# A change to a kernel

A Trainium2 kernel in raw Bass. Each change is traced through the code before it is run; then its result is given, and at the end why.

## The inputs

From the reference program:

~~~python
D_MODEL = 1024
BATCH = 1
SEQ = 256
DEPTH = 2
CHUNK = 64
N_A_LAYERS = DEPTH // 2
N_B_LAYERS = DEPTH - N_A_LAYERS
SSM_EXPAND = 2
D_INNER = SSM_EXPAND * D_MODEL
SSM_HEAD_DIM = 64
SSM_HEADS = D_INNER // SSM_HEAD_DIM
SSM_GROUPS = 8
SSM_HEADS_PER_GROUP = SSM_HEADS // SSM_GROUPS
D_STATE = 128
D_CONV = 4
CONV_DIM = D_INNER + 2 * SSM_GROUPS * D_STATE
D_IN_PROJ = 2 * D_INNER + 2 * SSM_GROUPS * D_STATE + SSM_HEADS
DT_MIN = 1e-3
DT_MAX = 1e-1
SB_HEADS = 16
SB_HEAD_DIM = D_MODEL // SB_HEADS
SB_WIDTH = SB_HEADS * SB_HEAD_DIM
Q_BLOCK = 128
D_FF = 4 * D_MODEL
DEEPNORM_ALPHA = (2 * DEPTH) ** 0.25
DEEPNORM_BETA = (8 * DEPTH) ** -0.25
LN_EPS = 1e-5
RMS_EPS = 1e-5
DEPTH_2 = 1
H_A = 8
HD_A = 64
W_A = H_A * HD_A
MOBA_BLOCK = 256
MOBA_TOPK = 3
Q_CHUNK = 64
NUM_BUCKETS = 32
MAX_EXACT = NUM_BUCKETS // 2
MAX_DISTANCE = 128
H_B = 4
HD_B = 128
W_B = H_B * HD_B
CONV_K = 4
DN_CHUNK = 64
N_GROUPS = 4
EXPERTS_PER_GROUP = 8
TOPK_IN_GROUP = 2
D_FF_EXPERT = 256
def setup_inputs(seed=0):
    out = dict(first_inputs(seed))
    for name, value in second_inputs(seed + 1).items():
        if name != "x":
            out[name + "_2"] = value
    return out
def setup_inputs(seed=0):
    import zlib
    import numpy as np
    out = dict(_drawn_inputs(seed))
    spreads = {}
    factors = {'ssm_conv_b': 3.473,
     'rel_bias_2': 3.225,
     'final_norm_w_2': 7.716,
     'norm1_w_2': 8.0,
     'norm2_w_2': 5.204,
     'b_mod_2': 3.135,
     'onorm_w_2': 8.0,
     'b_rg_2': 8.0,
     'b_re_2': 45.626}
    for name, (base, spread) in spreads.items():
        noise = np.random.default_rng([zlib.crc32(name.encode()), seed]).standard_normal(out[name].shape)
        drawn = base * np.exp(spread * noise) if base else spread * noise
        out[name] = jnp.asarray(drawn.astype(out[name].dtype))
    for name, factor in factors.items():
        out[name] = (out[name] * factor).astype(out[name].dtype)
    return out
~~~

## The kernel

This version passes the check below. Parts that the changes do not touch are left out, as marked.

~~~python
from contextlib import ExitStack
import concourse.bass as bass
from concourse import mybir
F32 = mybir.dt.float32
F32R = mybir.dt.float32r
ACT = mybir.ActivationFunctionType
ALU = mybir.AluOpType
AX_X = mybir.AxisListType.X
P = 128
T = 256
TT = T // P
D = 1024
KD = D // P
ALPHA = 4.0 ** 0.25
LN_EPS = 1e-5
RMS_EPS = 1e-5
EPS2 = 1e-6
NEG = -1e30
D_INNER = 2048
XT_TILES = D_INNER // P
GROUPS = 8
PAIRS = 16
CHUNKS = 16
SB_PAIRS = 8
EXPERTS = 32
H_A = 8
H_B = 4
UNIT = 2048
RING = 6
AHEAD = 4
COUNTS = [("in", 24), ("out", 8), ("mod0", 4), ("mlp0", 32), ("mod1", 4), ("k", 4), ("q", 4), ("v", 4), ("o", 4),
          ("mod2", 4), ("mlp1", 32), ("mod3", 4), ("qa", 2), ("ka", 2), ("va", 2), ("conv2", 6), ("zb", 2), ("gate", 8),
          ("mod4", 4), ("up_a", 2), ("up_b", 2), ("wout2", 4), ("mod5", 4), ("moe", 96)]
FIRST = {}
_n = 0
for _name, _count in COUNTS:
    FIRST[_name] = _n
    _n += _count
UNITS = _n
CONST = {}
_n = 0
for _name, _count in [("ident", 128), ("anti", 128), ("triu_ones", 256), ("mask_neg", 256), ("later", 128),
                      ("before", 128), ("rank", 8)]:
    CONST[_name] = (_n, _n + _count)
    _n += _count
CONST_W = _n
COLS = {}
_n = 0
for _name, _count in [("conv_w", 128), ("conv_b", 32), ("skip", 16), ("norm_w", 16), ("conv2_w", 48), ("c", 8)]:
    COLS[_name] = (_n, _n + _count)
    _n += _count
COLS_W = _n
ROWS = {}
_n = 0
for _name, _count in [("dt_bias", 32), ("a_log", 32), ("a_log2", 4), ("dt_bias2", 4), ("onorm", 128),
                      ("b_route", 36)]:
    ROWS[_name] = (_n, _n + _count)
    _n += _count
# ... lines 59 to 65 stand in the diff
    _down = 24 * ((_e - 1) // 8) + (3 * _n + 1 if _n else 23)
    MOE_ORDER += ([24 * _g + max(3 * _n - 1, 0), 24 * _g + max(3 * _n, 1)] if _e < 32 else []) + [_down]
COUNT = dict(COUNTS)
MLP_ORDER = [0, 1, 3, 2]
for _e in range(3, 16):
    MLP_ORDER += [2 * _e - 1, 2 * _e - 2]
MLP_ORDER += [30, 31]
STAGE = {"vkq": [("v", 0), ("v", 1), ("v", 2), ("k", 0), ("q", 0), ("v", 3)] + [(n, k) for k in range(1, 4) for n in ("k", "q")],
         "o": [("o", n) for n in (0, 2, 1, 3)],
         "moe": [("moe", n) for n in MOE_ORDER], "mlp0": [("mlp0", n) for n in MLP_ORDER],
         "mlp1": [("mlp1", n) for n in MLP_ORDER]}
STAGES_IN_ORDER = ("in", "out", "mlp0", "vkq", "o", "mlp1", "va", "zb", "qa", "ka", "conv2", "gate", "up_a", "up_b",
                   "wout2", "moe")
ORDER = [u for name in STAGES_IN_ORDER
         for u in (STAGE[name] if name in STAGE else [(name, n) for n in range(COUNT[name])])]
UNITS = len(ORDER)
PLACE = {u: p for p, u in enumerate(ORDER)}
def at(name, n=0):
    return PLACE[name, n]
def gate_up_at(e, half):
    g, n = divmod(e, 8)
    return at("moe", 24 * g + (half if n == 0 else 3 * n - 1 + half))
def down_at(e):
    g, n = divmod(e, 8)
    return at("moe", 24 * g + (3 * n + 4 if n < 7 else 23))
def gated_by(e, nt):
    return 2 + nt * e if e >= 0 else 0
CONV_HALVES = (1, 1, 2, 1, 1, 2, 1, 1)
CONV_IN_HEAD = {1: 1, 2: 2, 4: 3, 5: 4, 7: 5}
def up_at(m, e):
    return at(f"mlp{m}", max(2 * e - 1, 0))
def mlp_down_at(m, e):
    return at(f"mlp{m}", 2 * e + 2 if e < CHUNKS - 1 else 31)
def kq_at(i):
    return at(("k", "q")[i % 2], i // 2)
O_BANKS = ((5, 1), (0, 3))
DENSE = (4, 3)
def wait(eng, sem, value):
    if isinstance(value, int) and value <= 0:
        return
    eng.wait_ge(sem, value)
class Steps:
    def __init__(self, eng, sem):
        self.eng, self.sem, self.n = eng, sem, 0
    def __call__(self, instruction):
        self.n += 1
        instruction.then_inc(self.sem, 1)
        self.eng.wait_ge(self.sem, self.n)
def build(nc, x, weights, small, consts, levels, onehot, cols, rows, ln_rows, rms_rows, b_mod, rel_bias, out):
    with ExitStack() as ctx:
        def mem(name, kib, shape, dt=F32):
            return nc.alloc_sbuf_tensor_at(name, shape, dt, offset=16512 + int(kib * 1024))
        def sem(name):
            return ctx.enter_context(nc.semaphore(name))
        ctx.enter_context(nc.sbuf_tensor("arena", [P, 212800 // 4], F32))
        PS = ctx.enter_context(nc.psum_tensor("banks", [P, 8, 512], F32))
        table_dram = nc.dram_tensor("bias_table", (H_A, TABLE_W), F32)
        h_dram = nc.dram_tensor("h_rows", (T, D), F32)
        raw = [mem(f"raw{j}", 16 * j, [P, UNIT]) for j in range(RING)]
        lo = [mem(f"w_lo{j}", 16 * j, [P, UNIT], F32R) for j in range(RING)]
        hi = [mem(f"w_hi{j}", 16 * j + 8, [P, UNIT], F32R) for j in range(RING)]
        h = mem("h", 96, [P, TT, D])
        hTh = mem("hT_hi", 104, [P, KD, T], F32R)
        hTl = mem("hT_lo", 112, [P, KD, T], F32R)
        const = mem("const", 120, [P, CONST_W])
        col = mem("col", 124.25, [P, COLS_W])
        row = mem("row", 125.25, [P, ROWS_W])
        tiny = mem("tiny", 126.25, [P, 384])
        ln_row = mem("ln_gain_bias", 128, [P, 2, D])
        ident = const[:, slice(*CONST["ident"])]
        anti = const[:, slice(*CONST["anti"])]
        triu_ones = const[:, slice(*CONST["triu_ones"])]
        triu, ones = triu_ones[:, 0:128], triu_ones[:, 128:256]
        mask_neg = const[:, slice(*CONST["mask_neg"])]
        later = const[:, slice(*CONST["later"])]
        before = const[:, slice(*CONST["before"])]
        rank = const[:, slice(*CONST["rank"])]
        cc = {n: col[:, a:b] for n, (a, b) in COLS.items()}
        rr = {n: row[:, a:b] for n, (a, b) in ROWS.items()}
        stats = tiny[:, 0:24].rearrange("p (t c s) -> p t c s", t=2, c=2)
# ... lines 146 to 257 left out
        S = Signals()
        raw_ready = [S[f"raw_ready{j}"] for j in range(RING)]
        def bank(n, m=1):
# ... lines 261 to 282 left out
        def _(act):
# ... lines 284 to 290 left out
            def tr_high(r, n, bank):
                act.wait_ge(S["tr_done"], 4 * r + n + 1)
                A(hTh[:, 4 * (n % 2):4 * (n % 2) + 4, n // 2 * P:(n // 2 + 1) * P], tr_bank(n, bank), ACT.Copy
                  ).then_inc(S["tr_hi"], 1)
# ... lines 295 to 599 left out
            def group_high(g, half, bank=7):
                act.wait_ge(S["tr_done"], 28 + 2 * g + half + 1)
                A(hgh[g % 2][:, 4 * half:4 * half + 4, :], tr_bank(0, bank), ACT.Copy).then_inc(S["tr_hi"], 1)
# ... lines 603 to 642 left out
            with act.If(crowd <= CROWD):
# ... lines 644 to 650 left out
        def _(pe):
# ... lines 652 to 1129 left out
            pe.wait_ge(S["yb_lo"], 2)
            pe.wait_ge(S["gate_read"], 8)
            last_two(lambda n, t: tile_N(at("up_b", n), t, tiles(ybTh, ybTl), 0, 4,
                                         [[PS[:, 4 + 2 * n + b, :] for b in range(TT)]], True, True))
            def wout2_tile(n, t):
                pe.wait_ge(S["tr_lo"], 20 + 2 * t + n % 2 + 1)
                return tile_N(at("wout2", n), t, hT, 4 * (n % 2), 4, [[PS[:, 2 * (n // 2) + c, :] for c in range(TT)]],
                              n % 2 == 0, n % 2 == 1)
            to_T_tile(5, 0, mm_a, 20, 0)
            wout2_tile(0, 0)
            wout2_tile(1, 0)
            to_T_tile(5, 1, mm_a, 20, 0)
            wout2_tile(2, 0)
            wout2_tile(3, 0).then_inc(S["tile_done"], 1)
            for n in range(2):
                wout2_tile(n, 1).then_inc(S["unit_done"], 1)
            to_T_tile(6, 0, hn, 24, 0)
            for n in range(2, 4):
                wout2_tile(n, 1).then_inc(S["unit_done"], 1)
            def logits(t):
                pe.wait_ge(S["tr_lo"], 24 + 2 * t + 2)
                return small_tile(PS[:, 0, 64 * t:64 * t + 36], t, 40, 36)
            def dense(half, t):
                return tile_N(gate_up_at(0, half), t, hT, 4 * half, 4, [[PS[:, b, :] for b in DENSE]], half == 0,
                              half == 1)
            logits(0)
            dense(0, 0)
            to_T_tile(6, 1, hn, 24, 0)
            dense(1, 0)
            logits(1).then_inc(S["small_mm"], 1)
            dense(0, 1).then_inc(S["unit_done"], 1)
            dense(1, 1).then_inc(S["unit_done"], 1)
            pe.wait_ge(S["rt_done"], 1)
            oh = route[:, 0, :, 0:4]
            mm(PS[:, 2, 0:4], before, oh[:, 0, :], start=True, stop=True)
            mm(PS[:, 2, 4:8], ones, oh[:, 0, :], start=True, stop=False)
            mm(PS[:, 2, 4:8], before, oh[:, 1, :], start=False, stop=True)
            mm(PS[:, 2, 8:12], ones, oh[:, 0, :], start=True, stop=False)
            mm(PS[:, 2, 8:12], ones, oh[:, 1, :], start=False, stop=True).then_inc(S["small_mm"], 1)
            def gather_half(g, half, bank=7):
                for c in range(4):
                    for t in range(TT):
                        d = (4 * half + c) * P
                        last = mm(tr_bank(0, bank)[:, c, :], hn[:, t, d:d + P], gather[:, g, t, :],
                                  start=t == 0, stop=t == 1)
                last.then_inc(S["tr_done"], 1)
            pe.wait_ge(S["gather_ready"], 1)
            gather_half(0, 0)
            gather_half(0, 1, 0)
            def moe(nt):
                outs = [[PS[:, 3 + (c if nt == 1 else 2 * c + t), :] for t in range(nt)] for c in range(2)]
                def gate_up(e, half):
                    g = e // 8 % 2
                    unit_N(gate_up_at(e, half), tiles(hgh[g], hgl[g]) if nt == 1 else hT, 4 * half, 4,
                           [[PS[:, e % 2 if nt == 1 else t, :] for t in range(nt)]], half == 0, half == 1, nt)
                def transposes(e):
                    pe.wait_ge(S["gu_done"], gated_by(e, nt))
                    if e:
                        pe.wait_ge(S["act_lo"], 32 + e)
                    if nt == 1 and e == 0:
                        for c in range(2):
                            for t in range(TT):
                                last = mm(PS[:, 2, c * P:(c + 1) * P], ubuf[0][:, 256 * t + c * P:256 * t + (c + 1) * P],
                                          gather[:, 0, t, :], start=t == 0, stop=t == 1)
                        last.then_inc(S["e_tr"], 1)
                        return
                    for t in range(nt):
                        for c in range(2):
                            last = pe.transpose(PS[:, 2, (nt * c + t) * P:(nt * c + t + 1) * P],
                                                ubuf[e % 2][:, 256 * t + c * P:256 * t + (c + 1) * P], ident)
                    last.then_inc(S["e_tr"], 1)
                def down(e, start, stop):
                    pe.wait_ge(S["act_lo"], 32 + e + 1)
                    unit_N(down_at(e), tiles(eTh[e % 2], eTl[e % 2]), 0, 2, outs, start, stop, nt)
                def scatter_half(g, t):
                    wait(pe, S["sc_read"], 2 * g + t)
                    for c in range(2):
                        pe.wait_ge(S["yg_lo"], 2 * g + c + 1)
                        for n, part in enumerate((ygh, ygl)):
                            last = mm(PS[:, 5 + c, :], scatter[:, g, t * P:(t + 1) * P],
                                      part[:, 512 * c:512 * c + 512], start=n == 0, stop=n == 1)
                    last.then_inc(S["sc_mm"], 1)
                pe.wait_ge(S["mod_read"], 12)
                if nt == 1:
                    pe.wait_ge(S["gather_ready"], 2)
                    for g in range(4):
                        for t in range(TT):
                            last = mm(PS[:, 2, 8 * g:8 * g + 8], gather[:, g, t, :], comb[:, t, 8 * g:8 * g + 8],
                                      start=t == 0, stop=t == 1)
                    last.then_inc(S["small_mm"], 1)
                    for g in range(4):
                        for t in range(TT):
                            o = (g % 2) * T + t * P
                            last = pe.transpose(PS[:, 5 + g // 2, o:o + P], gather[:, g, t, :], ident)
                        if g % 2:
                            last.then_inc(S["sct_mm"], 1)
                    pe.wait_ge(S["sct_sb"], 2)
                    pe.wait_ge(S["slot_read"], 1)
                for e in range(EXPERTS + 1):
                    g, n = divmod(e, 8)
                    if nt == 1 and n == 0 and g < 4:
                        pe.wait_ge(S["tr_lo"], 28 + 2 * g + 2)
                    if 1 <= e < EXPERTS:
                        wait(pe, S["gu_done"], gated_by(e - 2 if nt == 1 else e - 1, nt))
                        gate_up(e, 0)
                    if e >= 1:
                        transposes(e - 1)
                    if 1 <= e < EXPERTS:
                        gate_up(e, 1)
                    if nt == 1 and g and n in (3, 5):
                        scatter_half(g - 1, n // 2 - 1)
                    if nt == 1 and g < 3 and n in (4, 6):
                        pe.wait_ge(S["tr_lo"], 28 + 2 * (g + 1) + n // 2 - 2)
                        gather_half(g + 1, n // 2 - 2)
                    if e >= 1:
                        before_g, last_n = divmod(e - 1, 8)
                        if nt == 1 and last_n == 0:
                            wait(pe, S["yg_sb"], 2 * before_g)
                        down(e - 1, last_n == 0 if nt == 1 else e == 1, last_n == 7 if nt == 1 else e == EXPERTS)
                if nt == 1:
                    for t in range(TT):
                        scatter_half(3, t)
            pe.wait_ge(S["small_read"], 6 + 1)
            crowd = pe.value_load(most[0:1, 0:1], min_val=0, max_val=T)
            with pe.If(crowd <= CROWD):
                moe(1)
            with pe.Else():
                moe(2)
        @block.vector
        def _(dve):
            tt, ts, stt = dve.tensor_tensor, dve.tensor_scalar, dve.scalar_tensor_tensor
            step = Steps(dve, S["dve_step"])
            def split(u):
                if u >= UNITS:
                    return
                dve.wait_ge(S["w_hi_done"], u + 1)
                tt(lo[u % RING][:, :], raw[u % RING][:, :], hi[u % RING][:, :].bitcast(F32), ALU.subtract
                   ).then_inc(S["w_lo_done"], 1)
            def tr_low(r, n, bank):
                dve.wait_ge(S["tr_hi"], 4 * r + n + 1)
                a = (slice(None), slice(4 * (n % 2), 4 * (n % 2) + 4), slice(n // 2 * P, (n // 2 + 1) * P))
                tt(hTl[a], tr_bank(n, bank), hTh[a].bitcast(F32), ALU.subtract).then_inc(S["tr_lo"], 1)
            def to_T(r, banks=4):
                for n in range(4):
                    tr_low(r, n, banks + n)
            def tile_low(r, t, banks):
                for n in range(2 * t, 2 * t + 2):
                    tr_low(r, n, banks + t + 2 * (n % 2))
            def softplus(out, n, s, before=0):
                dve.wait_ge(s, before + 1)
                step(ts(su[:, 0:n], st[:, 0:n], 1.0, None, ALU.add))
                step(ts(sv[:, 0:n], su[:, 0:n], -1.0, None, ALU.add))
                step(tt(sv[:, 0:n], st[:, 0:n], sv[:, 0:n], ALU.subtract))
                step(dve.reciprocal(su[:, 0:n], su[:, 0:n]))
                step(tt(sv[:, 0:n], sv[:, 0:n], su[:, 0:n], ALU.mult))
                dve.wait_ge(s, before + 2)
                step(tt(sv[:, 0:n], sv[:, 0:n], sw[:, 0:n], ALU.add))
                step(stt(out, sx[:, 0:n], 0.0, sv[:, 0:n], ALU.max, ALU.add))
            to_T(0)
            for j in range(AHEAD):
                split(j)
            dve.wait_ge(S["small_hi_done"], 2)
            tt(small_lo[:, :], small_raw[:, :], small_hi[:, :].bitcast(F32), ALU.subtract
               ).then_inc(S["small_lo_done"], 1)
            for n in range(16):
                dve.wait_ge(S["conv_first"], 2 * n + 2)
# ... lines 1296 to 1776 left out
            def moe(nt):
# ... lines 1778 to 1794 left out
                def group_low(g, half, bank=7):
                    dve.wait_ge(S["tr_hi"], 28 + 2 * g + half + 1)
# ... lines 1797 to 1857 left out
            with dve.If(crowd <= CROWD):
# ... lines 1859 to 2076 left out
~~~

## The check

Each version is built for the chip and then run in the instruction-level simulator with its race detector on. The run must end, and the outputs must be finite and agree with the reference within bounds. A version can fail by a data race, a semaphore race, a deadlock, NaN or inf, wrong values, a read of memory that it has not written, or a refusal by the build. The simulator fills memory that was never written with NaN and refuses most reads of bytes that still belong to an earlier tile.

## Change 1, to the kernel above

~~~diff
--- before.py
+++ after.py
@@ -59,7 +59,7 @@
 ROWS_W = _n
 SMALL_W = 76
 TABLE_W = 384
-CROWD = P
+CROWD = -1
 MOE_ORDER = [0, 1]
 for _e in range(1, 33):
     _g, _n = divmod(_e, 8)
~~~

### Trace

1. The diff has one hunk. `CROWD = P` (128) becomes `CROWD = -1`. The printed users are `If(crowd <= CROWD)` on PE, ACT and DVE. No buffer, bank, semaphore, shape or index expression changes.

2. Which branch runs? PE loads `crowd = pe.value_load(most[0:1, 0:1], min_val=0, max_val=T)`, so it lies in 0..256. `crowd <= -1` is false for 0, 128 and 256, taking the compare as signed. PE runs `moe(2)`. The printed ACT and DVE conditions use the same constant, so no engine is left in the other branch. The routed path is replaced by the dense path over both token tiles.

3. Is the weight stream still consumed in order? `MOE_ORDER` and `ORDER` do not use `CROWD`. For e=1 PE takes `gate_up_at(1,0)` = unit 2, `gate_up_at(1,1)` = unit 3, then `down_at(0)` = unit 4. For e=9: units 26, 27, then `down_at(8)` = 28. At e=32 only `down(31)` remains, at 24*3+23 = 95. Both values of nt issue this sequence, so the ring order holds.

4. Do the gate semaphores fit nt=2? Expert 0 is computed before the If into banks 4 and 3 (`DENSE`), and `gated_by(0,2)` = 2. At e=1 PE waits gu_done 2; at e=2, 4; at e=16, `gated_by(15,2)` = 32; at e=32, `transposes(31)` waits 64. That is two increments per expert, consistent with two tiles. `act_lo` is awaited at 33 for e=0 and 64 for e=31, the same in both branches. The matching increments are left out.

5. Output banks: `outs` is banks 3, 4 for c=0 and 5, 6 for c=1. `down(0)` starts there at loop e=1, while banks 4 and 3 held expert 0's gate and up. `transposes(0)` has waited gu_done 2 and `down(0)` waits act_lo 33, so those reads are finished. Accumulation starts at e==1 and stops at e==32, one group per bank. Gate/up uses banks 0 and 1; transposes fill bank 2 with 4*128 = 512 columns, exactly 2 KiB. No open group shares a bank, so no two open groups that both start meet in one bank × quadrant, which the Trainium skill's PSUM page rules out.

6. Bank 2 held the count matmuls in columns 0..11. PE passes `gather_ready` 1 before the If. The gather matrices come after routing positions, but the reader of those columns is left out. The slot matmuls and `slot_read` belong only to nt=1, so dropping that wait removes its producer too.

7. Bank 0 deserves more care. `gather_half(0, 1, 0)` writes it before either branch. In nt=1, e=0 waits `tr_lo` 30, proving the high and low copies have left it. In nt=2 that wait is skipped, and `gate_up(1,0)` writes PS[:, 0] after gu_done 2. Can ACT's `group_high(0, 1, 0)` still be reading? Its definition is printed outside the If; its call is left out. DVE's `group_low` is defined inside `moe(nt)`. If the high copy runs only for nt=1, bank 0 has no reader. If ACT runs it before its If, ordering must come through gu_done or another left-out signal. The printed lines neither show the read nor close it. It stays open as a possible bank race.

8. Bank 0 also held logits. `dense` and routing follow, and PE passes `rt_done` 1 before the gather write, so the routing reads are over. Bank 7 received the other gathered half, and nt=2 never writes bank 7 again.

9. Could a skipped consumer hang the kernel? The nt=1 waits on `sct_sb`, `slot_read`, `yg_lo`, `yg_sb` and `sc_read` all sit in code that nt=2 does not enter. The waits left are mod_read, gu_done, act_lo and the weight waits inside `unit_N`; an unconsumed tr_done count blocks nobody. The ACT and DVE halves of moe(2) are left out.

10. Values: the dense path multiplies all 256 tokens by every expert. Transposing `ubuf` with `ident` for both tiles and accumulating 32 experts is the complete sum if the gating multiplies by the routing weights, zero where an expert is not chosen. That multiply is left out. Operands are `hT`, whose second tile was awaited by `logits(1)` through tr_lo 28.

11. The forecast: the change forces an existing, complete fallback whose printed order, banks and counts agree. The riskiest access is PE's write of bank 0 at expert 1 without the tr_lo 30 wait; gu_done 2 is the only printed line before it. A race there ranks first among failures, but no printed read establishes it. A pass is somewhat more likely.

Verdict before the run: it passes the check (chance of passing: 57 in 100).

### Result

The version failed with a data race.

~~~text
PsumBankConflict: PSUM bank conflict (core 0): Activation READ(banks) and the earlier PE WRITE(banks) both use PSUM bank 0, partitions 0-31, and nothing orders them: the earlier instruction is PE instruction #6211 and engine Activation is only synchronized with PE instructions through #6209.
Prior Instruction I-10999 :  PE Matmult out=[dt.float32@banks_set:[[4096, 128], [1, 512]]] in=[dt.float32r@w_lo0_55_set:[[2048, 128], [1, 512]], dt.float32r@hT_hi_68_set:[[2048, 128], [1, 128]]] start_tensor_calc=False stop_tensor_calc=False tile_size=(128, 128) tile_position=(0, 0) 
Current Instruction I-1754 : ACT Activation wait:S[tr_done]>=30 out=[dt.float32r@group_T_hi0_173_set+512:[[1024, 128], [1, 512]]] in=[dt.float32@banks_set:[[4096, 128], [1, 512]], 0, 1, 0] func=ActivationFunctionType.Copy  update:S[tr_hi]++1
~~~

## Trying a fix

Step 7 already found this: ACT's `wait:S[tr_done]>=30` is `group_high(0, 1, 0)` reading bank 0, and PE #6211 is a bank 0 matmul of `gate_up(1, 0)`. `CROWD = -1` selects `moe(2)`, which skips the `tr_lo` 30 wait. The repair must await that read, which raises `tr_hi` to 30.

~~~diff
--- before.py
+++ after.py
@@ -1226,4 +1226,6 @@
                     pe.wait_ge(S["sct_sb"], 2)
                     pe.wait_ge(S["slot_read"], 1)
+                else:
+                    pe.wait_ge(S["tr_hi"], 28 + 2)
                 for e in range(EXPERTS + 1):
                     g, n = divmod(e, 8)
~~~

The failing instruction itself raises `tr_hi`, so count 30 orders its read of bank 0 before every gate and up matmul of `moe(2)`. ACT was synchronized only through #6209, so its read does not need the later PE write and no cycle is expected. The `tr_lo` count would hang if `group_low` is skipped for nt=2, which is likely. The remaining risk is a DVE read of bank 0 or a second fault in the left-out halves of `moe(2)`. Chance of passing: 77 in 100.

The patched version passed the check.

The run confirms that awaiting `tr_hi` 30 closes the reported conflict and hangs nothing; it does not cover a chip, where the patched version was not run. The patch cures the fault and keeps the dense branch. The wait stands before the loop, so it also orders the bank 1 matmuls of `gate_up(1, 0)` after the copy, which bank 0 alone does not need. That `group_low` is likely skipped for nt=2 was a guess at left-out lines, still untested.

## Why change 1 failed

The Trainium skill's PSUM page decides it: a TensorE write and a ScalarE read on one bank × quadrant at once raise `PSUM_COLLISION`, status 1004. Before the change only the routed branch ran, and its g=0 `tr_lo` wait protected bank 0; the dense branch had the same gap, not taken there. A chip is exposed if the two overlap (not run), although printed dense code never uses the copied data.

The trace in hindsight. Step 7 found the exact bank, write and reader, then left them open: "If the high copy runs only for nt=1, bank 0 has no reader." Step 11 turned that open question into a pass with "no printed read establishes it". Its "gu_done 2 is the only printed line before it" is also wrong: between the gather and that write PE also passes `small_read` 7 and `mod_read` 12, though the message shows that none of these orders ACT's copy.

The printed code leaned the other way. `group_high(g, half, bank=7)` stands at the level of `tr_high`, outside ACT's If, and has a `bank` argument. The only printed `gather_half` call with another bank is `gather_half(0, 1, 0)`, issued before PE's If. DVE's `group_low`, by contrast, sits inside `moe(nt)`. That points to an ACT copy before the branch, and gu_done 2 is no proof that it is over.

Step 9 asked only whether skipped waits could hang; the removed `tr_lo` 30 wait was an ordering. Step 5's "those reads are finished" and step 8's "the routing reads are over" also rest on increments not printed, though the patched version passes with no fault reported there.

To carry over. When a constant switches a kernel to its other branch, list the waits the old branch made on work issued before the branch, and find, in the new branch or ahead of it, what orders its first conflicting access to each PSUM bank or SBUF buffer that this work may still be using.
